# Final residual stage: the even column blocks now keep their bare products in DRAM, and the input rows, the add and the row squares move to the reload

A Trainium2 kernel in Tile, reviewed for correctness before it was run.

## The reference

~~~python
import math
import jax, jax.numpy as jnp
from jax import lax
import numpy as np
D_MODEL = 2048
BATCH = 1
SEQ = 512
DEPTH = 1
NORM_EPS = 1e-6
N_BRANCH = 4
BRANCH_WIDTH = D_MODEL // 2
NUM_BUCKETS = 32
MAX_DISTANCE = 128
A_QK_DIM = 64
A_V_DIM = 2 * A_QK_DIM
A_HEADS = BRANCH_WIDTH // A_V_DIM
A_WIDTH = A_HEADS * A_V_DIM
Q_BLOCK = 128
B_HEAD_DIM = 64
B_HEADS = BRANCH_WIDTH // B_HEAD_DIM
B_KV_HEADS = B_HEADS // 4
B_WIDTH = B_HEADS * B_HEAD_DIM
WINDOW = 128
C_HEAD_DIM = 64
C_HEADS = BRANCH_WIDTH // C_HEAD_DIM
C_WIDTH = C_HEADS * C_HEAD_DIM
C_GROUPS = 2
C_STATE = 128
C_CONV = 4
CHUNK = 128
C_CONV_CH = C_WIDTH + 2 * C_GROUPS * C_STATE
D_WIDTH = BRANCH_WIDTH
D_CONV = 31
IN_SPLITS = (
    2 * A_HEADS * A_QK_DIM, 2 * A_HEADS * A_QK_DIM, A_WIDTH, A_WIDTH,
    B_WIDTH, B_KV_HEADS * B_HEAD_DIM, B_KV_HEADS * B_HEAD_DIM, B_WIDTH,
    C_CONV_CH, C_HEADS, C_WIDTH,
    2 * D_WIDTH, D_WIDTH,
    N_BRANCH * D_MODEL,
)
N_IN = sum(IN_SPLITS)
kernel_name = "hybrid_diffattn_swa_ssd_conformer"
def _split_points():
    pts, acc = [], 0
    for n in IN_SPLITS[:-1]:
        acc += n
        pts.append(acc)
    return pts
def rms_norm(x, w):
    xf = x.astype(jnp.float32)
    y = xf * lax.rsqrt(jnp.mean(xf * xf, axis=-1, keepdims=True) + NORM_EPS)
    return (y * w.astype(jnp.float32)).astype(x.dtype)
def layer_norm(x, w, b):
    xf = x.astype(jnp.float32)
    mu = jnp.mean(xf, axis=-1, keepdims=True)
    xc = xf - mu
    var = jnp.mean(xc * xc, axis=-1, keepdims=True)
    y = xc * lax.rsqrt(var + NORM_EPS) * w.astype(jnp.float32) + b.astype(jnp.float32)
    return y.astype(x.dtype)
def causal_depthwise_conv(x, w, b):
    k = w.shape[0]
    y = lax.conv_general_dilated(
        x, w[:, None, :].astype(x.dtype), window_strides=(1,), padding=[(k - 1, 0)],
        dimension_numbers=("NWC", "WIO", "NWC"), feature_group_count=x.shape[-1])
    return y + b.astype(x.dtype)
def t5_bucket(dist):
    n = jnp.maximum(dist, 0)
    max_exact = NUM_BUCKETS // 2
    nf = jnp.maximum(n, 1).astype(jnp.float32)
    large = max_exact + (jnp.log(nf / max_exact) / math.log(MAX_DISTANCE / max_exact)
                         * (NUM_BUCKETS - max_exact)).astype(jnp.int32)
    large = jnp.minimum(large, NUM_BUCKETS - 1)
    return jnp.where(n < max_exact, n, large)
def diff_attention(q, k, v, lam, lam_init, subln_w, bias_table):
    b, s = q.shape[:2]
    nblk = s // Q_BLOCK
    q_blocks = (q * (A_QK_DIM ** -0.5)).reshape(
        b, nblk, Q_BLOCK, A_HEADS, 2, A_QK_DIM).swapaxes(0, 1)
    k_pos = jnp.arange(s)
    def block(args):
        qb, start = args
        q_pos = start + jnp.arange(Q_BLOCK)
        dist = q_pos[:, None] - k_pos[None, :]
        bias = bias_table[t5_bucket(dist)].astype(jnp.float32)
        bias = jnp.where((dist >= 0)[..., None], bias, -jnp.inf).transpose(2, 0, 1)
        logits = jnp.einsum("bqhmd,bkhmd->bhmqk", qb, k).astype(jnp.float32) + bias[:, None]
        p = jax.nn.softmax(logits, axis=-1)
        a = (p[:, :, 0] - lam * p[:, :, 1]).astype(v.dtype)
        return jnp.einsum("bhqk,bkhe->bqhe", a, v)
    starts = jnp.arange(nblk) * Q_BLOCK
    out = lax.map(block, (q_blocks, starts))
    out = out.swapaxes(0, 1).reshape(b, s, A_HEADS, A_V_DIM)
    out = rms_norm(out, subln_w) * (1.0 - lam_init)
    return out.reshape(b, s, A_WIDTH)
def sliding_window_attention(q, k, v, sinks, bias_table):
    b, s = q.shape[:2]
    nb = s // WINDOW
    g = B_HEADS // B_KV_HEADS
    qb = (q * (B_HEAD_DIM ** -0.5)).reshape(b, nb, WINDOW, B_KV_HEADS, g, B_HEAD_DIM)
    def band(t):
        tb = t.reshape(b, nb, WINDOW, B_KV_HEADS, B_HEAD_DIM)
        prev = jnp.concatenate([jnp.zeros_like(tb[:, :1]), tb[:, :-1]], axis=1)
        return jnp.concatenate([prev, tb], axis=2)
    kb, vb = band(k), band(v)
    qi = jnp.arange(WINDOW)[:, None]
    kj = jnp.arange(2 * WINDOW)[None, :]
    dist = WINDOW + qi - kj
    k_pos = jnp.arange(nb)[:, None, None] * WINDOW - WINDOW + kj
    valid = (dist >= 0) & (dist < WINDOW) & (k_pos >= 0)
    bias = bias_table[t5_bucket(dist)].astype(jnp.float32)
    bias = bias.transpose(2, 0, 1).reshape(B_KV_HEADS, g, WINDOW, 2 * WINDOW)
    logits = jnp.einsum("bnqhgd,bnkhd->bnhgqk", qb, kb).astype(jnp.float32) + bias
    logits = jnp.where(valid[:, None, None], logits, -jnp.inf)
    sink = sinks.reshape(B_KV_HEADS, g).astype(jnp.float32)[:, :, None, None]
    sink = jnp.broadcast_to(sink, logits.shape[:-1] + (1,))
    p = jax.nn.softmax(jnp.concatenate([logits, sink], axis=-1), axis=-1)[..., :-1]
    out = jnp.einsum("bnhgqk,bnkhd->bnqhgd", p.astype(vb.dtype), vb)
    return out.reshape(b, s, B_WIDTH)
def ssd_mixer(xbc, dt_raw, z, conv_w, conv_b, dt_bias, a_log, d_skip, norm_w):
    b, s, _ = xbc.shape
    xbc = jax.nn.silu(causal_depthwise_conv(xbc, conv_w, conv_b))
    xs, bm, cm = jnp.split(xbc, [C_WIDTH, C_WIDTH + C_GROUPS * C_STATE], axis=-1)
    nc = s // CHUNK
    e = C_HEADS // C_GROUPS
    x = xs.reshape(b, nc, CHUNK, C_GROUPS, e, C_HEAD_DIM)
    bm = bm.reshape(b, nc, CHUNK, C_GROUPS, C_STATE)
    cm = cm.reshape(b, nc, CHUNK, C_GROUPS, C_STATE)
    dt = jax.nn.softplus((dt_raw + dt_bias).astype(jnp.float32))
    a = -jnp.exp(a_log.astype(jnp.float32))
    dt_c = dt.reshape(b, nc, CHUNK, C_GROUPS, e)
    a_cum = jnp.cumsum((dt_c * a.reshape(C_GROUPS, e)).transpose(0, 3, 4, 1, 2), axis=-1)
    xdt = x * dt_c[..., None].astype(x.dtype)
    seg = a_cum[..., :, None] - a_cum[..., None, :]
    causal = jnp.tril(jnp.ones((CHUNK, CHUNK), dtype=bool))
    decay = jnp.exp(jnp.where(causal, seg, -jnp.inf)).astype(x.dtype)
    cb = jnp.einsum("bclgn,bcsgn->bgcls", cm, bm)
    y_diag = jnp.einsum("bgcls,bgecls,bcsgep->bclgep", cb, decay, xdt)
    decay_states = jnp.exp(a_cum[..., -1:] - a_cum).astype(x.dtype)
    states = jnp.einsum("bclgn,bgecl,bclgep->bcgepn", bm, decay_states, xdt)
    chunk_decay = jnp.exp(a_cum[..., -1]).astype(x.dtype)
    def step(h, inp):
        dec, st = inp
        return dec[..., None, None] * h + st, h
    h0 = jnp.zeros_like(states[:, 0])
    _, prev = lax.scan(step, h0, (jnp.moveaxis(chunk_decay, -1, 0), jnp.moveaxis(states, 1, 0)))
    prev = jnp.moveaxis(prev, 0, 1)
    y_off = jnp.einsum("bclgn,bcgepn,bgecl->bclgep", cm, prev, jnp.exp(a_cum).astype(x.dtype))
    y = (y_diag + y_off + x * d_skip.reshape(C_GROUPS, e)[..., None].astype(x.dtype))
    y = y.reshape(b, s, C_WIDTH)
    yg = (y * jax.nn.silu(z)).reshape(b, s, C_GROUPS, C_WIDTH // C_GROUPS)
    return rms_norm(yg, norm_w.reshape(C_GROUPS, -1)).reshape(b, s, C_WIDTH)
def conformer_conv(glu_in, conv_w, conv_b, ln_w, ln_b):
    val, gate = jnp.split(glu_in, 2, axis=-1)
    h = val * jax.nn.sigmoid(gate)
    h = causal_depthwise_conv(h, conv_w, conv_b)
    h = layer_norm(h, ln_w, ln_b)
    return jax.nn.silu(h)
def setup_inputs(seed: int = 0) -> dict:
    key = jax.random.key(seed)
    ks = jax.random.split(key, 24)
    f32 = jnp.float32
    nrm = lambda k, shape, sc: jax.random.normal(k, shape, f32) * sc
    dt = jnp.exp(jax.random.uniform(ks[8], (DEPTH, C_HEADS), f32,
                                    minval=math.log(1e-3), maxval=math.log(1e-1)))
    return {
        "x": nrm(ks[0], (BATCH, SEQ, D_MODEL), 1.0),
        "norm_w": 1.0 + nrm(ks[1], (DEPTH, D_MODEL), 0.02),
        "w_in": nrm(ks[2], (DEPTH, D_MODEL, N_IN), D_MODEL ** -0.5),
        "diff_lambda": nrm(ks[3], (DEPTH, 4, A_QK_DIM), 0.1),
        "diff_subln_w": 1.0 + nrm(ks[4], (DEPTH, A_V_DIM), 0.02),
        "swa_sinks": nrm(ks[5], (DEPTH, B_HEADS), 0.5),
        "ssd_conv_w": nrm(ks[6], (DEPTH, C_CONV, C_CONV_CH), C_CONV ** -0.5),
        "ssd_conv_b": nrm(ks[7], (DEPTH, C_CONV_CH), 0.02),
        "ssd_dt_bias": dt + jnp.log(-jnp.expm1(-dt)),
        "ssd_a_log": jnp.log(jax.random.uniform(ks[9], (DEPTH, C_HEADS), f32, minval=1.0, maxval=16.0)),
        "ssd_d": 1.0 + nrm(ks[10], (DEPTH, C_HEADS), 0.02),
        "ssd_norm_w": 1.0 + nrm(ks[11], (DEPTH, C_WIDTH), 0.02),
        "conf_conv_w": nrm(ks[12], (DEPTH, D_CONV, D_WIDTH), D_CONV ** -0.5),
        "conf_conv_b": nrm(ks[13], (DEPTH, D_WIDTH), 0.02),
        "conf_ln_w": 1.0 + nrm(ks[14], (DEPTH, D_WIDTH), 0.02),
        "conf_ln_b": nrm(ks[15], (DEPTH, D_WIDTH), 0.02),
        "w_branch": nrm(ks[16], (DEPTH, N_BRANCH, BRANCH_WIDTH, D_MODEL), BRANCH_WIDTH ** -0.5),
        "w_out": nrm(ks[17], (DEPTH, D_MODEL, D_MODEL), D_MODEL ** -0.5),
        "rel_bias": nrm(ks[18], (NUM_BUCKETS, A_HEADS + B_HEADS), 0.5),
        "final_norm_w": 1.0 + nrm(ks[19], (D_MODEL,), 0.02),
    }
def reference(x, norm_w, w_in, diff_lambda, diff_subln_w, swa_sinks, ssd_conv_w, ssd_conv_b,
              ssd_dt_bias, ssd_a_log, ssd_d, ssd_norm_w, conf_conv_w, conf_conv_b, conf_ln_w,
              conf_ln_b, w_branch, w_out, rel_bias, final_norm_w):
    b, s, _ = x.shape
    bias_a = rel_bias[:, :A_HEADS]
    bias_b = rel_bias[:, A_HEADS:]
    for l in range(DEPTH):
        h = rms_norm(x, norm_w[l])
        proj = jnp.einsum("bsd,dn->bsn", h, w_in[l])
        (aq, ak, av, ag, bq, bk, bv, bg, cxbc, cdt, cz, dglu, dg, mg) = jnp.split(
            proj, _split_points(), axis=-1)
        lam_init = 0.8 - 0.6 * math.exp(-0.3 * l)
        lq1, lk1, lq2, lk2 = (diff_lambda[l, i].astype(jnp.float32) for i in range(4))
        lam = jnp.exp(jnp.sum(lq1 * lk1)) - jnp.exp(jnp.sum(lq2 * lk2)) + lam_init
        ya = diff_attention(aq.reshape(b, s, A_HEADS, 2, A_QK_DIM),
                            ak.reshape(b, s, A_HEADS, 2, A_QK_DIM),
                            av.reshape(b, s, A_HEADS, A_V_DIM),
                            lam, lam_init, diff_subln_w[l], bias_a)
        ya = ya * jax.nn.silu(ag)
        g = B_HEADS // B_KV_HEADS
        yb = sliding_window_attention(bq.reshape(b, s, B_KV_HEADS, g, B_HEAD_DIM),
                                      bk.reshape(b, s, B_KV_HEADS, B_HEAD_DIM),
                                      bv.reshape(b, s, B_KV_HEADS, B_HEAD_DIM),
                                      swa_sinks[l], bias_b)
        yb = yb * jax.nn.silu(bg)
        yc = ssd_mixer(cxbc, cdt, cz, ssd_conv_w[l], ssd_conv_b[l], ssd_dt_bias[l],
                       ssd_a_log[l], ssd_d[l], ssd_norm_w[l])
        yd = conformer_conv(dglu, conf_conv_w[l], conf_conv_b[l], conf_ln_w[l], conf_ln_b[l])
        yd = yd * jax.nn.silu(dg)
        branches = jnp.stack([ya, yb, yc, yd], axis=2)
        up = jnp.einsum("bsir,ird->bsid", branches, w_branch[l])
        gates = jax.nn.sigmoid(mg.reshape(b, s, N_BRANCH, D_MODEL))
        merged = jnp.sum(gates * up, axis=2)
        x = x + jnp.einsum("bsd,de->bse", merged, w_out[l])
    return rms_norm(x, final_norm_w)
_first_inputs = setup_inputs
def setup_inputs(seed=0):
    import zlib
    import numpy as np
    out = dict(_first_inputs(seed))
    spreads = {}
    factors = {'norm_w': 3.084,
     'diff_lambda': 8.0,
     'diff_subln_w': 32.849,
     'swa_sinks': 64.0,
     'ssd_conv_b': 24.864,
     'ssd_d': 64.0,
     'ssd_norm_w': 48.176,
     'conf_conv_b': 8.0,
     'conf_ln_w': 38.49,
     'conf_ln_b': 37.737,
     'final_norm_w': 8.477}
    for name, (base, spread) in spreads.items():
        noise = np.random.default_rng([zlib.crc32(name.encode()), seed]).standard_normal(out[name].shape)
        drawn = base * np.exp(spread * noise) if base else spread * noise
        out[name] = __import__('jax').numpy.asarray(drawn.astype(out[name].dtype))
    for name, factor in factors.items():
        out[name] = (out[name] * factor).astype(out[name].dtype)
    return out
_narrow_inputs = setup_inputs
def setup_inputs(seed=0):
    out = dict(_narrow_inputs(seed))
    wider = {'diff_subln_w': 5.29,
     'ssd_d': 12.0,
     'ssd_norm_w': 6.09,
     'conf_ln_w': 5.32,
     'conf_ln_b': 5.32,
     'final_norm_w': 3.27}
    for name, times in wider.items():
        mean = out[name].mean()
        out[name] = (mean + times * (out[name] - mean)).astype(out[name].dtype)
    return out
_drawn_inputs = setup_inputs
def setup_inputs(seed=0):
    import zlib
    import numpy as np
    out = dict(_drawn_inputs(seed))
    spreads = {}
    factors = {}
    for name, (base, spread) in spreads.items():
        noise = np.random.default_rng([zlib.crc32(name.encode()), seed]).standard_normal(out[name].shape)
        drawn = base * np.exp(spread * noise) if base else spread * noise
        out[name] = __import__('jax').numpy.asarray(drawn.astype(out[name].dtype))
    for name, factor in factors.items():
        out[name] = (out[name] * factor).astype(out[name].dtype)
    return out
~~~

## The kernel before

This version passed the check below.

Parts that the change does not touch are left out, as marked.

~~~python
import math
from contextlib import ExitStack
import numpy as np
import concourse.bass as bass
import concourse.tile as tile
from concourse import mybir
from concourse._compat import with_exitstack
from concourse.masks import make_identity, make_upper_triangular
F32 = mybir.dt.float32
F32R = mybir.dt.float32r
AF = mybir.ActivationFunctionType
ALU = mybir.AluOpType
AX = mybir.AxisListType
PSUM = bass.MemoryType.PSUM
DRAM = bass.MemoryType.DRAM
P = 128
S = 512
D = 2048
NT = S // P
KT = D // P
BW = 1024
NB = BW // P
EPS = 1e-6
BIG = -1e30
LAM_INIT = 0.8 - 0.6 * math.exp(-0.3 * 0)
AQ, AK, AV, AG = 0, 1024, 2048, 3072
BQ, BK, BV, BG = 4096, 5120, 5376, 5632
CX, CB, CC = 6656, 7680, 7936
CDT, CZ = 8192, 8208
DV, DGT, DG = 9232, 10256, 11280
MG = 12304
N_IN = MG + 4 * D
KH = KT // 2
NGATE = 4 * D // (2 * S)
NGROUP = NGATE + 1
BRANCHES = (2, 3, 0, 1)
EARLY = (CB, CC, CB + P, CC + P, CX, CX + P)
PLA = 6
TCKW = {"schedule_with_timeline_sim": True}
# ... lines 40 to 97 left out
def hybrid_trunk(ctx, tc, x, norm_w, w_in, diff_lambda, diff_subln_w, swa_sinks, ssd_conv_w,
# ... lines 99 to 101 left out
    V, A, G, T = nc.vector, nc.scalar, nc.gpsimd, nc.tensor
    pools = {}
    def open_pool(name, bufs=1, side="left", **kw):
        pools[name] = tc.tile_pool(name=name, bufs=bufs, side=side, reuse_waits="tile", **kw)
# ... lines 106 to 109 left out
    const = ctx.enter_context(tc.tile_pool(name="const", bufs=1, side="left"))
    sp = ctx.enter_context(tc.tile_pool(name="sp", bufs=4, side="left"))
    ps = ctx.enter_context(tc.tile_pool(name="ps", bufs=1, space=PSUM))
    dram = ctx.enter_context(tc.tile_pool(name="dram", bufs=1, space=DRAM))
# ... lines 114 to 122 left out
    def acc_tile():
        return ps.tile([P, S], F32, tag="acc", bufs=3, name="acc")
    def tr_tile():
        return ps.tile([P, S], F32, tag="tr", bufs=2, name="tr")
    def s_tile(m):
        return ps.tile([P, S], F32, tag=f"s{m}", name=f"s{m}")
    def o_tile():
        return ps.tile([P, S], F32, tag="o", name="o")
    def tmp(n=S):
        return tp.tile([P, S], F32, tag="t", name="t")[:, :n]
    def early(n=S):
        return tp.tile([P, 516], F32, tag="ev", name="ev")[:, :n]
    def keep(tag):
        return yp.tile([P, S], F32, tag=tag, name="keep_" + tag)
    def hold(dt=F32):
        return tp.tile([P, S], dt, tag="hd", bufs=6, name="hd")
    def split(src, hi, lo):
        A.copy(hi, src)
        V.tensor_tensor(lo, src, hi.bitcast(F32), op=ALU.subtract)
    ph = next_phase("start")
    nwr = tmp(P)
    nc.scalar.dma_start(nwr[:KT], bass.AP(norm_w.tensor, norm_w.offset, [[P, KT], [1, P]]))
    ident = const.tile([P, P], F32, name="ident")
    make_identity(nc, ident)
    mhalf = const.tile([P, 8], F32, name="mhalf")
    G.memset(mhalf, -0.5)
    tri = const.tile([P, P], F32, name="tri")
    ones = const.tile([P, P], F32, name="ones")
    rows = tmp(3 * P).rearrange("p (a b) -> p a b", a=3)
    def pow_rstd(dst, src, n, scale):
        u = sp.tile([P, 8], F32, tag="pw", name="pw")
        V.tensor_scalar(u[:, :n], src, scale, EPS, op0=ALU.mult, op1=ALU.add)
        G.tensor_tensor(dst, u[:, :n], mhalf[:, :n], op=ALU.pow)
    def row_of_tokens(cols4):
        pt = tr_tile()
# ... lines 158 to 178 left out
    def halves_of(sh, *srcs, tag="w"):
        hi = (wp if tag == "w" else mgw).tile(sh, F32R, tag=tag + "h", name="wh")
        lo = (wp if tag == "w" else mgw).tile(sh, F32R, tag=tag + "l", name="wl")
        if len(srcs) == 1:
            A.copy(hi, srcs[0])
            V.tensor_tensor(lo, srcs[0], hi.bitcast(F32), op=ALU.subtract)
        else:
            for j, src in enumerate(srcs):
                A.copy(hi[:, j], src)
            for j, src in enumerate(srcs):
                V.tensor_tensor(lo[:, j], src, hi[:, j].bitcast(F32), op=ALU.subtract)
        return hi, lo
    def strassen_piece(key):
# ... lines 192 to 195 left out
        if key[0] == "s1":
            k = key[3]
            if k % 2 == 0:
                y = mgw.tile(sh, F32, tag="vr", name="vr")
                nc.sync.dma_start(y, wv[:, KH + k:KH + k + 2, n2:n2 + S])
                t2s[st, gi, k // 2] = (mgt.tile(sh, F32, tag="t2", name="t2"), y)
            t2, y = t2s[st, gi, k // 2]
            x = wp.tile(sh, F32, tag="wr", name="wr")
# ... lines 204 to 217 left out
        if key[0] == "s0":
            x = wp.tile(sh, F32, tag="wr", name="wr")
            nc.sync.dma_start(x, wv[:, r * KH + 2 * kp:r * KH + 2 * kp + 2, n1:n1 + S])
            return halves_of(sh, x)
        if r == 1 and gi == 0:
            x = wp.tile(sh, F32, tag="wr", name="wr")
# ... lines 224 to 229 left out
        x = wp.tile(sh, F32, tag="wr", name="wr")
# ... lines 231 to 235 left out
    def make_piece(i):
# ... lines 237 to 248 left out
        raw = wp.tile(sh, F32, tag="wr", name="wr")
        nc.sync.dma_start(raw, src)
        hi = wp.tile(sh, F32R, tag="wh", name="wh")
        lo = wp.tile(sh, F32R, tag="wl", name="wl")
        A.copy(hi, raw)
        V.tensor_tensor(lo, raw, hi.bitcast(F32), op=ALU.subtract)
        pieces[i] = (hi, lo)
# ... lines 256 to 264 left out
    nwc = const.tile([P, KT], F32, name="nwc")
# ... lines 266 to 268 left out
    hhq = [hp.tile([P, 4, S], F32R, tag="hh", name="hh") for _ in range(4)]
    hlq = [hp.tile([P, 4, S], F32R, tag="hl", name="hl") for _ in range(4)]
    hh = [hhq[k // 4][:, k % 4, :] for k in range(KT)]
    hl = [hlq[k // 4][:, k % 4, :] for k in range(KT)]
    ssq = const.tile([P, NT, 4], F32, name="ssq")
    rst = const.tile([P, NT], F32, name="rst")
    rb = const.tile([P, S], F32, name="rb")
    xv = x[0].rearrange("(t p) c -> p t c", p=P)
    xt = []
    def load_x(q):
        xq = []
        for a in range(2):
            xa = ph.tile([P, 2, S], F32, tag="x", bufs=8, name="xt")
            nc.sync.dma_start(xa, xv[:, 2 * a:2 * a + 2, q * S:(q + 1) * S])
            xq += [xa[:, 0], xa[:, 1]]
        xt.append(xq)
    first = [acc_tile(), acc_tile()]
    cyc = [lambda: s_tile(0), lambda: s_tile(1), tr_tile, tr_tile, o_tile]
# ... lines 287 to 292 left out
    for k in range(KT):
# ... lines 294 to 302 left out
        V.scalar_tensor_tensor(hl[k], pt, nwc[:, k:k + 1], hh[k].bitcast(F32), op0=ALU.mult, op1=ALU.subtract)
        junk = tmp()
        xc = xt[q][k % 4]
        if k % 2 == 0:
            A.activation(junk, xc, AF.Square, accum_out=ssq[:, k % 4, q:q + 1])
        else:
            V.tensor_tensor_reduce(junk, xc, xc, 1.0, 0.0, ALU.mult, ALU.add, ssq[:, k % 4, q:q + 1])
        for n in range(2):
            wh, wl = pieces[k // 8 * 2 + n]
# ... lines 312 to 316 left out
    sst = const.tile([P, NT], F32, name="sst")
# ... lines 318 to 322 left out
    def bcast_row(ap, n, name):
        t = const.tile([P, n], F32, name=name)
        nc.sync.dma_start(t, bass.AP(ap.tensor, ap.offset, [[0, P], [1, n]]))
        return t
    VR = [("cb", ssd_conv_b, 12), ("fb", conf_conv_b, 8), ("lw", conf_ln_w, 8),
# ... lines 328 to 333 left out
    NV = base
# ... lines 335 to 337 left out
    cols = const.tile([P, NV + 248], F32, name="cols")
# ... lines 339 to 347 left out
    def gemm(acc, keys, xs):
        n = 0
        last = len(keys) * 8 - 1
        for key in keys:
            wh, wl = next_piece(key)
            for k in range(8):
                xh, xl = xs[n]
                T.matmul(acc, lhsT=wh[:, k, :], rhs=xh, start=(n == 0), stop=False)
                T.matmul(acc, lhsT=wh[:, k, :], rhs=xl, start=False, stop=False)
                T.matmul(acc, lhsT=wl[:, k, :], rhs=xh, start=False, stop=(n == last))
                n += 1
    hx = list(zip(hh, hl))
    def proj(c, bank=None):
        acc = bank() if bank else acc_tile()
        gemm(acc, [("p", c, 0), ("p", c, 1)], hx)
        return acc
    gate_d = dram.tile([4, NT, P, D], F32, name="gate_d")
    val_d = dram.tile([NT, P, BW], F32, name="val_d")
    y_d = dram.tile([4, NB, P, S], F32, name="y_d")
    raw_d = dram.tile([len(EARLY), P, S], F32, name="raw_d")
    silu_d = dram.tile([3, NB, P, S], F32, name="silu_d")
    a21_d = dram.tile([2, KH // 2, P, 2, S // 2], F32R, name="a21_d")
    H2 = S // 2
    close_pool(phase.pop(), "tp")
    sab = open_pool("sab")
    mgw = open_pool("mgw", 2, "right")
    mgt = open_pool("mgt", 4, "right")
    mge = open_pool("mge", 3, "right")
    state["limit"] = first_up
    sums, aq = {}, {"h": (hhq, hlq)}
    for n in (1, 2, 3):
        sh, sl = (sab.tile([P, KH, H2], F32R, name=f"s{n}{o}") for o in "hl")
        for kp in range(KH // 2):
            sums["h", n, kp] = sh[:, 2 * kp:2 * kp + 2], sl[:, 2 * kp:2 * kp + 2]
    def put(hi, lo, src):
        A.copy(hi, src)
        V.tensor_tensor(lo, src, hi.bitcast(F32), op=ALU.subtract)
    def whole(dst, hi, lo):
        V.tensor_tensor(dst, hi.bitcast(F32), lo.bitcast(F32), op=ALU.add)
    def make_sums(kp):
        x1, x2 = ev_pair(), ev_pair()
        q, rows2 = kp // 2, slice(kp % 2 * 2, kp % 2 * 2 + 2)
        whole(x1, hhq[q][:, rows2], hlq[q][:, rows2])
# ... lines 391 to 397 left out
    def make_s4(kp):
        x = ev_pair()
        q, rows2 = kp // 2, slice(kp % 2 * 2, kp % 2 * 2 + 2)
        for part, o in ((hhq, 0), (hlq, 1)):
# ... lines 402 to 406 left out
    def stat(st, n, k, t):
        if n == 4 and st == "h" or n == 3 and st == "m":
            return block(st, k, t, 1)
        c = slice(t * P, (t + 1) * P)
        if st == "m" and n < 3:
            c = slice((n - 1) * H2 + t * P, (n - 1) * H2 + (t + 1) * P)
            return [part[:, c] for part in sums["m", k]]
        return [part[:, k % 2, c] for part in sums[st, n, k // 2]]
    def block(st, k, t, half):
        c = slice(half * H2 + t * P, half * H2 + (t + 1) * P)
        return [part[k // 4][:, k % 4, c] for part in aq[st]]
    def mm3(acc, x, w, first, last):
        T.matmul(acc, lhsT=x[0], rhs=w[0], start=first, stop=False)
        T.matmul(acc, lhsT=x[0], rhs=w[1], start=False, stop=False)
        T.matmul(acc, lhsT=x[1], rhs=w[0], start=False, stop=last)
    def ev_pair():
        return mge.tile([P, 2, S], F32, tag="e", name="e")
    def gate_place(gi, half, right, a, last):
        d = a if a is not None and last else ev_pair()
        return [d[:, 0], d[:, 1]]
    def gate(gi, half, t, right, dst, a, bank, spare):
        tt = half * 2 + t
        src = bank
        if a is not None:
            V.tensor_tensor(dst, a, bank, op=ALU.add)
            src = dst
        if gi == NGATE:
            A.activation(dst, src, AF.Copy, scale=rst[:, tt:tt + 1])
            G.dma_start(val_d[tt][:, right * S:(right + 1) * S], dst)
            return
        n = gi % 2 * S + right * 2 * S
        A.activation(dst, src, AF.Sigmoid, scale=rst[:, tt:tt + 1])
        G.dma_start(gate_d[gi // 2, tt][:, n:n + S], dst)
    def early_proj(i, bank, dst):
        acc = proj(EARLY[i], bank) if bank else first[i]
        V.tensor_tensor(dst, acc, rb, op=ALU.mult)
        G.dma_start(raw_d[i], dst)
    def first_products(st, between):
        u2 = ev_pair()
        ba = [acc_tile(), acc_tile()]
        for r in range(2):
            for kp in range(KH // 2):
                wh, wl = next_piece(("s0", st, r, kp))
                for j in range(2):
                    k = 2 * kp + j
                    for t in range(2):
                        x = block(st, r * KH + k, t, 0)
                        for a, b in ((x[0], wh), (x[0], wl), (x[1], wh)):
                            T.matmul(ba[t], lhsT=a, rhs=b[:, j], start=(r == 0 and k == 0 and a is x[0] and b is wh),
                                     stop=(k == KH - 1 and a is x[1]), skip_group_check=True)
            if r == 0:
                for t in range(2):
                    A.copy(u2[:, t], ba[t])
        between(ba)
        return ba, u2
    def first_of_h(ba):
        make_sums(0)
        u = ev_pair()
        for t in range(2):
            gate(0, 0, t, 0, u[:, t], None, ba[t], None)
        for i in range(2, len(EARLY), 2):
            e = ev_pair()
            early_proj(i, o_tile, e[:, 0])
            early_proj(i + 1, tr_tile, e[:, 1])
            make_sums(i // 2)
        make_sums(3)
    def restore():
        for kp in range(KH // 2):
            for part, o in zip((hhq, hlq), range(2)):
                G.dma_start(part[kp // 2][:, kp % 2 * 2:kp % 2 * 2 + 2, H2:], a21_d[o, kp])
    def strassen(st, gi, place, finish, between, after_sums=None):
        if gi == 0:
            ba, u2 = first_products(st, between)
# ... lines 480 to 487 left out
        for k in range(KH):
            (xh, xl), (yh, yl) = next_piece(("s1", st, gi, k))
            ends = (k == 0, k == KH - 1)
            for bank, x, w in ((ba, lambda t: block(st, k, t, 0), (xh[0], xl[0])),
                               (bc, lambda t: stat(st, 2, k, t), (yh[:, 0], yl[:, 0])),
                               (bd, lambda t: stat(st, 3, k, t), (yh[:, 1], yl[:, 1])),
                               (bb, lambda t: stat(st, 1, k, t), (xh[1], xl[1]))):
                if w[0] is not None:
                    for t in range(2):
                        mm3(bank[t], x(t), w, *ends)
        if after_sums is not None:
            after_sums()
        if gi > 0:
            u2 = ev_pair()
            for t in range(2):
                A.copy(u2[:, t], ba[t])
        u3 = ev_pair()
        for t in range(2):
            V.tensor_tensor(u2[:, t], u2[:, t], bc[t], op=ALU.add)
# ... lines 507 to 512 left out
        for r in rest(st, gi):
            bank, a = (ba, bd, bb)[r], (u2 if r else None)
            d = place(gi, r % 2, r // 2, a, r == rest(st, gi)[-1])
            split_rows = (st, gi, r) == ("m", 1, 2)
            for kps in ([0], [1], [2, 3]) if split_rows else ([kp] for kp in range(KH // 2)):
                w = [next_piece(("s2", st, gi, r, kp)) for kp in kps]
                steps = [(i, j, t) for i in range(len(kps)) for j in range(2) for t in range(2)]
                for i, j, t in sorted(steps, key=lambda a: a[2]) if len(kps) > 1 else steps:
                    k, (wh, wl) = 2 * kps[i] + j, w[i]
                    x = stat(st, 4, k, t) if r == 2 else block(st, KH + k, t, r)
                    T.matmul(bank[t], lhsT=x[0], rhs=wh[:, j], start=False, stop=False, skip_group_check=True)
                    T.matmul(bank[t], lhsT=x[0], rhs=wl[:, j], start=False, stop=False, skip_group_check=True)
                    T.matmul(bank[t], lhsT=x[1], rhs=wh[:, j], start=False, stop=(k == KH - 1), skip_group_check=True)
            if (st, gi, r) == ("h", 0, 1):
                for kp in range(KH // 2):
                    make_s4(kp)
            if (st, gi) == ("h", NGROUP - 1) and r == 2:
                restore()
            for t in range(2):
                finish(gi, r % 2, t, r // 2, d[t], None if a is None else a[:, t], bank[t], bank[t])
    e = ev_pair()
    for i in range(2):
        early_proj(i, None, e[:, i])
    for gi in range(NGROUP):
        strassen("h", gi, gate_place, gate, first_of_h)
    close_pool("mge", "mgt", "mgw", "sab")
    yp = open_pool("yp", NB, "right")
    tp = open_pool("tp", 4, "right")
    ml = open_pool("ml", 2, "right")
    def silu_of(acc, dst):
        sg = early()
        V.tensor_tensor(dst, acc, rb, op=ALU.mult)
        A.activation(sg, dst, AF.Sigmoid)
        V.tensor_tensor(dst, dst, sg, op=ALU.mult)
    alog = bcast_row(ssd_a_log, 16, "alog")
    dtb = bcast_row(ssd_dt_bias, 16, "dtb")
    drow = bcast_row(ssd_d, 16, "drow")
    neg_a = const.tile([P, 16], F32, name="neg_a")
    dcol = const.tile([P, 8], F32, name="dcol")
    dt = const.tile([P, 4, 16], F32, name="dt")
    acum = const.tile([P, 64], F32, name="acum")
    cdec = const.tile([P, 4, 16], F32, name="cdec")
    sdec = const.tile([P, 4, 16], F32, name="sdec")
    acum_d = dram.tile([64, P], F32, name="acum_d")
    def load_dt():
        raw = early(KT * 16).rearrange("p (k c) -> p k c", k=KT)
        nc.sync.dma_start(raw, w_in_v[:, :, CDT:CDT + 16])
        w = ph.tile([P, KT, P], F32R, tag="se", bufs=2, name="dtw")
        A.copy(w[:, :, 0:16], raw)
        V.tensor_tensor(w[:, :, 16:32], raw, w[:, :, 0:16].bitcast(F32), op=ALU.subtract)
        A.copy(w[:, :, 32:P].rearrange("p k (c n) -> p k c n", n=16), raw.unsqueeze(2).to_broadcast([P, KT, 6, 16]))
        return w
    def do_dt(w):
# ... lines 566 to 575 left out
        lo = ph.tile([P, 64], F32, tag="d64", bufs=8, name="d64").rearrange("p (t c) -> p t c", t=NT)
        V.tensor_copy(lo, ptv[:, :, 16:32])
        v = ph.tile([P, 64], F32, tag="d64", bufs=8, name="d64").rearrange("p (t c) -> p t c", t=NT)
        V.tensor_tensor(v, ptv[:, :, 0:16], lo, op=ALU.add)
        V.tensor_tensor(v, v, dtb.unsqueeze(1).to_broadcast([P, NT, 16]), op=ALU.add)
        nabs = ph.tile([P, 64], F32, tag="d64", bufs=8, name="d64").rearrange("p (t c) -> p t c", t=NT)
        V.tensor_scalar(nabs, v, -1.0, None, op0=ALU.mult)
        V.tensor_tensor(nabs, nabs, v, op=ALU.min)
        u = ph.tile([P, 64], F32, tag="d64", bufs=8, name="d64").rearrange("p (t c) -> p t c", t=NT)
        A.activation(u, nabs, AF.Exp)
        den = ph.tile([P, 64], F32, tag="d64", bufs=8, name="d64").rearrange("p (t c) -> p t c", t=NT)
# ... lines 587 to 602 left out
        da = ph.tile([P, 64], F32, tag="d64", bufs=8, name="d64").rearrange("p (t c) -> p t c", t=NT)
# ... lines 604 to 619 left out
        for hf in range(2):
            V.tensor_copy(dcol[hf * 64:(hf + 1) * 64, :], dv[hf * 64:(hf + 1) * 64, :, hf])
    def conv4(c0, ch, dst):
        pad = early(S + 3)
        G.memset(pad[:, 0:3], 0.0)
# ... lines 625 to 633 left out
        A.activation(sg, c, AF.Sigmoid)
        V.tensor_tensor(dst, c, sg, op=ALU.mult)
    ph = next_phase("ssd")
    dtw = load_dt()
    for g in range(2):
        sz = []
        def gate_z():
            z = keep("yl")
            silu_of(proj(CZ + (g * 4 + len(sz)) * P), z)
            sz.append(z)
        bT, cT = hold(), hold()
        xT = []
# ... lines 646 to 651 left out
        for j in range(4):
            if g == 0 and j < 2:
                gate_z()
            xj = keep("yh")
            conv4(CX + (g * 4 + j) * P, g * 4 + j, xj)
            xT.append(xj)
        if g == 0:
            do_dt(dtw)
        dtg = dt[:, :, g * 8:(g + 1) * 8]
        xdt = ph.tile([P, NT, S], F32, tag="xdt", name="xdt")
        xdec = ph.tile([P, NT - 1, S], F32, tag="xdec", name="xdec")
# ... lines 663 to 675 left out
        for t in range(NT - 1):
            T.transpose(pt[:, t * P:(t + 1) * P], bT[:, t * P:(t + 1) * P], ident)
        A.copy(btok, pt[:, :3 * P])
        prev = [None] * NT
        pa = ml.tile([P, 2, S], F32, tag="ml", name="prev_a")
        pb = ml.tile([P, S], F32, tag="ml", name="prev_b")
# ... lines 682 to 695 left out
        for t in range(NT):
            se = ph.tile([P, 2, 8, P], F32, tag="se", bufs=2, name="se")
# ... lines 698 to 729 left out
        for j in range(4):
            V.tensor_tensor(xT[j], xT[j], sz[j], op=ALU.mult)
            if j == 0:
                A.activation(sqs, xT[j], AF.Square)
            else:
                sq = tmp()
                A.activation(sq, xT[j], AF.Square)
                G.tensor_tensor(sqs, sqs, sq, op=ALU.add)
        pt = tr_tile()
        for t in range(NT):
            T.matmul(pt[:, t:t + 1], lhsT=sqs[:, t * P:(t + 1) * P], rhs=ones[:, 0:1], start=True, stop=True)
        rs = sp.tile([P, 8], F32, tag="rs", name="rs")
# ... lines 742 to 754 left out
    for h in range(NB):
        vtok = keep("yh")
        G.dma_start(vtok.rearrange("p (t e) -> p t e", t=NT), val_d[:, :, h * P:(h + 1) * P].rearrange("t p e -> p t e"))
        vtoks.append(vtok)
    ph = next_phase("conv")
    cv = []
    csum = ph.tile([P, S], F32, tag="csum", name="csum")
# ... lines 762 to 765 left out
    def conv_taps(c, pad, y):
        def tap(j):
# ... lines 768 to 770 left out
            else:
                V.scalar_tensor_tensor(y, pad[:, j:j + S], w, y, op0=ALU.mult, op1=ALU.add)
            if j == 30 and c == 0:
                G.tensor_copy(csum, y)
            elif j == 30:
                G.tensor_tensor(csum, csum, y, op=ALU.add)
        return [lambda j=j: tap(j) for j in range(31)]
    for c in range(NB):
# ... lines 779 to 781 left out
        pad = ph.tile([P, 544], F32, tag="pad", bufs=3, name="pad")[:, :S + 30]
# ... lines 783 to 790 left out
        taps += conv_taps(c, pad, y)
        cv.append(y)
        stored_silu(0, c, DG)
        run_taps(8)
# ... lines 795 to 801 left out
    for c in range(NB):
        (G if c % 3 == 2 else V).tensor_tensor(cv[c], cv[c], mean, op=ALU.subtract)
        if c == 0:
            A.activation(csum, cv[c], AF.Square)
        else:
            sq = tmp()
            A.activation(sq, cv[c], AF.Square)
            V.tensor_tensor(csum, csum, sq, op=ALU.add)
    pt = tr_tile()
    for t in range(NT):
        T.matmul(pt[:, t:t + 1], lhsT=csum[:, t * P:(t + 1) * P], rhs=ones[:, 0:1], start=True, stop=True)
    rs = sp.tile([P, 8], F32, tag="rs", name="rs")
    pow_rstd(rs[:, :4], pt[:, :4], 4, 1.0 / BW)
    rd = row_of_tokens(rs)
    rbs = ph.tile([P, S], F32, tag="rbs", name="rbs")
    A.copy(rbs, rd)
    for j in range(2, 4):
        stored_silu(2, j, BG)
    for c in range(NB):
        sg = hold()
        G.dma_start(sg, silu_d[0, c])
        u = ph.tile([P, S], F32, tag="u", bufs=4, name="u")
        V.tensor_tensor(u, cv[c], rbs, op=ALU.mult)
        s2 = ph.tile([P, S], F32, tag="s2", bufs=4, name="s2")
# ... lines 826 to 831 left out
    rel = const.tile([P, 24], F32, name="rel")
    nc.sync.dma_start(rel[:32], rel_bias)
    nc.sync.dma_start(rel[32:34], ext)
    vec_d = dram.tile([24, 640], F32, name="vec_d")
# ... lines 836 to 851 left out
    def queries(acc, at):
        qs = []
        for m in range(2):
# ... lines 855 to 859 left out
            t = ph.tile([P, S], F32R, tag="qs", bufs=4, name="qs")
            A.copy(t[own], q[own])
            V.tensor_tensor(t[other], q[own], t[own].bitcast(F32), op=ALU.subtract)
            qs.append(t)
        return qs
    def keys(k, kk, kl):
        for m in range(2):
            own, other = halves(m)
            A.copy(kk[m][own], k[own])
            G.tensor_scalar(kk[m][other], k[own], 1.0, None, op0=ALU.mult)
            V.tensor_tensor(kl[m][own], k[own], kk[m][own].bitcast(F32), op=ALU.subtract)
            A.copy(kl[m][other], kl[m][own].bitcast(F32))
    def scores(dst, qs, i, kk, kl, k0, n):
        q = qs[:, i * P:(i + 1) * P]
        T.matmul(dst[:, :n], lhsT=q, rhs=kk[:, k0:k0 + n], start=True, stop=False)
        T.matmul(dst[:, :n], lhsT=q, rhs=kl[:, k0:k0 + n], start=False, stop=True)
    def toeplitz(dst, head, start, n):
        G.dma_start(dst, bass.AP(vec_d.tensor, vec_d.offset + head * 640 + start, [[1, P], [1, n]]))
    dl = tmp(256)
    G.dma_start(dl, bass.AP(diff_lambda.tensor, diff_lambda.offset, [[0, P], [1, 256]]))
# ... lines 880 to 882 left out
    l2 = const.tile([P, 2], F32, name="l2")
    V.tensor_reduce(l2, lp, axis=AX.X, op=ALU.add)
    A.activation(l2, l2, AF.Exp)
    nlam = const.tile([P, 1], F32, name="nlam")
    V.tensor_tensor(nlam, l2[:, 1:2], l2[:, 0:1], op=ALU.subtract)
    V.tensor_scalar(nlam, nlam, -LAM_INIT, None, op0=ALU.add)
    slw = const.tile([P, 1], F32, name="slw")
    V.tensor_scalar(slw, col("sl", 0), 1.0 - LAM_INIT, None, op0=ALU.mult)
    for h in range(8):
        tb = ph.tile([P, S], F32, tag="tb", bufs=2, name="tb")
# ... lines 893 to 902 left out
        ss = sp.tile([P, 8], F32, tag="ss", name="ss")
        for i in range(NT):
            n = (i + 1) * P
            mx = sp.tile([P, 2], F32, tag="mx", name="mx")
            sm = sp.tile([P, 2], F32, tag="sm", name="sm")
            pr = ph.tile([P, 2, S], F32, tag="pp", bufs=3, name="pr")[:, :, :n]
# ... lines 909 to 914 left out
            for m in range(2):
                A.activation(pr[:, m], pr[:, m], AF.Exp, bias=mx[:, m:m + 1], accum_out=sm[:, m:m + 1])
            V.reciprocal(sm, sm)
            V.tensor_tensor(sm[:, 1:2], sm[:, 1:2], nlam, op=ALU.mult)
# ... lines 919 to 923 left out
            aT = ph.tile([P, S], F32, tag="aT", bufs=3, name="aT")
            A.copy(aT[:, :n], pt[:, :n])
            for b in range(i + 1):
                T.matmul(po[:, i * P:(i + 1) * P], lhsT=aT[:, b * P:(b + 1) * P],
                         rhs=vtok[:, b * P:(b + 1) * P], start=(b == 0), stop=(b == i))
        on = tmp()
        for i in range(NT):
            A.activation(on[:, i * P:(i + 1) * P], po[:, i * P:(i + 1) * P], AF.Square,
                         accum_out=ss[:, i:i + 1])
        rs = sp.tile([P, 8], F32, tag="rs", name="rs")
        pow_rstd(rs[:, :4], ss[:, :4], 4, 1.0 / P)
# ... lines 935 to 944 left out
    for j in range(2):
        kk, kl = [yp.tile([P, S], F32R, tag="yh", name="kk") for _ in range(2)], [hold(F32R), hold(F32R)]
# ... lines 947 to 955 left out
        vk = keep("yh")
        A.copy(vk, pt)
        vt.append(vk)
    ph = next_phase("window")
    for j in range(8):
        tb = ph.tile([P, S], F32, tag="tb", bufs=2, name="tb")
# ... lines 962 to 973 left out
        for n in range(NT):
# ... lines 975 to 977 left out
            mx = sp.tile([P, 2], F32, tag="mx", name="mx")
            sm = sp.tile([P, 2], F32, tag="sm", name="sm")
            es = sp.tile([P, 2], F32, tag="es", name="es")
            p = ph.tile([P, S], F32, tag="pb", bufs=4, name="pb")
# ... lines 982 to 990 left out
            for m in range(2):
                pp = p[:, m * 256:m * 256 + nk]
                A.activation(pp, pp, AF.Exp, bias=mx[:, m:m + 1], accum_out=sm[:, m:m + 1])
            A.activation(es, es, AF.Exp)
            V.tensor_tensor(sm, sm, es, op=ALU.add)
# ... lines 996 to 1004 left out
            pT = ph.tile([P, S], F32, tag="aT", bufs=4, name="pT")
            A.copy(pT[:, :2 * nk], pt[:, :2 * nk])
            for m in range(2):
                for b in range(nb):
# ... lines 1009 to 1021 left out
    yq[1], yq[3] = open_pool("y1", 2), open_pool("y3", 2)
    gp = open_pool("gp", 2, "right")
    up = open_pool("up", 2, "right")
    sets = [[acc_tile, acc_tile, acc_tile, lambda: s_tile(0)], [lambda: s_tile(1), tr_tile, tr_tile, o_tile]]
    def load_y(bi):
        his = [yq[bi % 2].tile([P, 4, S], F32R, tag="y", name="yh") for _ in range(2)]
        los = [yq[2 + bi % 2].tile([P, 4, S], F32R, tag="y", name="yl") for _ in range(2)]
        for kp in range(NB // 2):
            raw = wp.tile([P, 2, S], F32, tag="wr", name="wr")
# ... lines 1031 to 1044 left out
    def merged_blocks(nb):
        mqh[nb] = (mx if nb > 1 else yq[0]).tile([P, 4, S], F32R, tag="mh" if nb > 1 else "y", name="mh")
        mql[nb] = (mx if nb > 1 else yq[2]).tile([P, 4, S], F32R, tag="ml" if nb > 1 else "y", name="ml")
# ... lines 1048 to 1050 left out
        if nb < 2:
            s3 = []
            for t in range(2):
                u = up.tile([P, S], F32, tag="u", name="u")
                V.tensor_tensor(u, own[t], own[2 + t], op=ALU.subtract)
                s3.append(u)
        for c in range(4):
            turn(nb, mqh[nb][:, c], mql[nb][:, c], [part(m, c) for m in (own[:2] + s3 if nb < 2 else own)])
# ... lines 1059 to 1064 left out
        for c in range(4):
            pair = [mp.tile([P, S], F32R, tag="m", name="sm") for _ in range(2)]
            sums["m", (nb - 2) * 4 + c] = pair
            turn(nb, *pair, [part(left[i], c) for i in (2, 3, 0, 1)])
        for t in range(2):
            V.tensor_tensor(own[t], own[t], left[t], op=ALU.subtract)
        for c in (0, 2):
            pair = [mp.tile([P, 2, S // 2], F32R, tag="m", name="sm") for _ in range(2)]
            sums["m", 4, (nb - 2) * 2 + c // 2] = pair
            turn(nb, *(o.rearrange("p j t -> p (j t)") for o in pair), [part(own[t], c + j) for j in range(2) for t in range(2)])
    ys = load_y(0)
    state["limit"] = first_m
    for bi, br in enumerate(BRANCHES):
        for nb in range(4):
            gt = gp.tile([P, NT, S], F32, tag="g", name="gt")
            G.dma_start(gt, gate_d[br, :, :, nb * S:(nb + 1) * S].rearrange("t p n -> p t n"))
            if nb == 1 and bi < 3:
                ys_next = load_y(bi + 1)
            accs = [bank() for bank in sets[nb % 2]]
            for k2 in range(NB // 2):
                wh, wl = next_piece(("u", br, nb, k2))
                for j in range(2):
                    k = 2 * k2 + j
                    for t in range(NT):
                        c = slice(t * P, (t + 1) * P)
                        mm3(accs[t], (ys[0][k // 4][:, k % 4, c], ys[1][k // 4][:, k % 4, c]),
                            (wh[:, j], wl[:, j]), k == 0, k == NB - 1)
            for t in range(NT):
                if bi == 0:
                    merged[t, nb] = mp.tile([P, S], F32, tag="m", name="m")
                    V.tensor_tensor(merged[t, nb], accs[t], gt[:, t], op=ALU.mult)
                else:
                    u = up.tile([P, S], F32, tag="u", name="u")
                    V.tensor_tensor(u, accs[t], gt[:, t], op=ALU.mult)
                    (V if bi == nb == 3 else G).tensor_tensor(merged[t, nb], merged[t, nb], u, op=ALU.add)
            if bi == 3:
                merged_blocks(nb)
        if bi < 3:
            ys = ys_next
    close_pool("up", "gp", "y3", "y1")
    mge = open_pool("mge", 3, "right")
    mgt = open_pool("mgt", 4, "right")
    mgw = open_pool("mgw", 2, "right")
    state["limit"] = len(seq)
    fs = const.tile([P, NT, 4], F32, name="fs")
    res_d = dram.tile([2, 2, P, 2, S], F32, name="res_d")
    xb = x[0].rearrange("(h t p) (e n) -> h e p t n", h=2, t=2, n=S)
    ob = out[0].rearrange("(t p) (e n) -> t e p n", p=P, n=S)
    ls = const.tile([P, NT], F32, name="ls")
    fw, res, parts = [], {}, {}
    def row_tiles():
        return [mp.tile([P, S], F32, tag="m", name="r") for _ in range(2)]
    def res_place(gi, half, right, a, last):
        if gi == 0:
            e = ev_pair()
            G.dma_start(e, xb[half, 2 * right])
            r = [e[:, 0], e[:, 1]]
        else:
            r = res[half, 1 + 2 * right] = row_tiles()
            for t in range(2):
                G.dma_start(r[t], xb[half, 1 + 2 * right][:, t])
        if a is not None:
            for t in range(2):
                V.tensor_tensor(r[t], r[t], a[:, t], op=ALU.add)
        return r
    def other_sums(half):
        last = 1 if half else 3
        for t in range(2):
            part = sp.tile([P, 1], F32, tag="fq", name="fq")
            rows_fs = fs[:, half * 2 + t, :]
            V.memset(rows_fs[:, last:last + 1], D * EPS)
            V.tensor_reduce(part, rows_fs, axis=AX.X, op=ALU.add)
            parts[half, t] = part
    def finish_row(half, t):
        last = 1 if half else 3
        fr = sp.tile([P, 1], F32, tag="fr", name="fr")
        V.tensor_scalar(fr, ls[:, half * 2 + t:half * 2 + t + 1], parts[half, t], 1.0 / D, op0=ALU.add, op1=ALU.mult)
        G.tensor_tensor(fr, fr, mhalf[:, :1], op=ALU.pow)
        for eb in (last, 0, 2, 4 - last):
            r = res[half, eb][t]
            if eb == last or half == 1:
                V.scalar_tensor_tensor(r, r, fr, fw[eb], op0=ALU.mult, op1=ALU.mult)
            elif eb == 2:
                V.tensor_scalar(r, r, fr, None, op0=ALU.mult)
            else:
                A.activation(r, r, AF.Copy, scale=fr)
            (nc.sync if eb % 2 else nc.scalar).dma_start(ob[half * 2 + t, eb], r)
    def residual(gi, half, t, right, dst, a, bank, spare):
        eb = gi + 2 * right
        tt = half * 2 + t
        final = gi == 1 and (half, right) in ((1, 0), (0, 1))
        if final and t == 0:
            other_sums(half)
        V.tensor_tensor(dst, dst, bank, op=ALU.add)
        A.activation(spare, dst, AF.Square, accum_out=ls[:, tt:tt + 1] if final else fs[:, tt, eb:eb + 1])
        if gi == 0:
            G.dma_start(res_d[half, right][:, t], dst)
        if final:
            finish_row(half, t)
        if (gi, half, right, t) == (1, 1, 0, 1):
            for e in (0, 2, 1):
                for r in res[0, e]:
                    V.tensor_tensor(r, r, fw[e], op=ALU.mult)
    def load_rest():
        close_pool("mgw")
        fin = open_pool("fin", 4, "right")
        for eb in range(4):
            f = fin.tile([P, S], F32, tag="f", name="fw")
            G.dma_start(f, bass.AP(final_norm_w.tensor, final_norm_w.offset + eb * S, [[0, P], [1, S]]))
            fw.append(f)
        for half in (1, 0):
            for right in range(2):
                r = res[half, 2 * right] = row_tiles()
                for t in range(2):
                    G.dma_start(r[t], res_d[half, right][:, t])
    def first_of_m(ba):
        d = res_place(0, 0, 0, None, False)
        for t in range(2):
            residual(0, 0, t, 0, d[t], None, ba[t], ba[t])
    strassen("m", 0, res_place, residual, first_of_m)
    strassen("m", 1, res_place, residual, None, load_rest)
    close_pool("fin", "mgt", "mge", "mp", "mx", "y2", "y0", "wp")
_INS = ["x", "norm_w", "w_in", "diff_lambda", "diff_subln_w", "swa_sinks", "ssd_conv_w", "ssd_conv_b",
        "ssd_dt_bias", "ssd_a_log", "ssd_d", "ssd_norm_w", "conf_conv_w", "conf_conv_b", "conf_ln_w",
        "conf_ln_b", "w_branch", "w_out", "rel_bias", "final_norm_w"]
_OUTS = [((1, 512, 2048), "float32")]
def shape_constants():
    buckets, exact, far = 32, 16, 128
    oh = np.zeros((34, 640), np.float32)
    for v in range(640):
        d = 511 - v
        if d < 0:
            oh[32, v] = 1.0
            continue
        if d < exact:
            b = d
        else:
            b = min(exact + int(math.log(d / exact) / math.log(far / exact) * (buckets - exact)), buckets - 1)
        oh[b, v] = 1.0
        if d >= 128:
            oh[33, v] = 1.0
    ext = np.zeros((2, 24), np.float32)
    ext[0, :] = BIG
    ext[1, 8:] = BIG
    return {"onehot": oh, "ext": ext}
def kernel(**inputs):
    import concourse.bacc as _bacc
    from concourse.bass_utils import run_bass_kernel_spmd as _run
    nc = _bacc.Bacc("TRN2", target_bir_lowering=False, num_devices=1)
    arrays, args = {}, []
    given = {n: np.ascontiguousarray(inputs[n]) for n in _INS}
    given.update(shape_constants())
    for name, a in given.items():
        arrays[f"in_{name}_dram"] = a
        args.append(nc.dram_tensor(f"in_{name}_dram", a.shape, mybir.dt.from_np(a.dtype), kind="ExternalInput").ap())
    for i, (shape, dtype) in enumerate(_OUTS):
        dt = mybir.dt.from_np(np.dtype(dtype))
        args.append(nc.dram_tensor(f"out_{i}_dram", shape, dt, kind="ExternalOutput").ap())
    with tile.TileContext(nc, **TCKW) as tc:
        hybrid_trunk(tc, *args)
    r = _run(nc, [arrays], core_ids=[0])
    return r.results[0]["out_0_dram"]
~~~

## The change

In the last projection, column blocks 0 and 2 no longer fetch the residual rows of `x` before their products finish. They are drained like the gate products and stored bare in `res_d`. Later the rows of `x` are loaded into the row tiles, the stored product is added by an accumulating DMA, and the sums of squares are taken from the result. The final norm weights are still loaded as soon as the weight-sum pool is free, while the row reload moves behind the second output of the second group, which takes staging work off the first group.

~~~diff
--- before.py
+++ after.py
@@ -1110,20 +1110,18 @@
     res_d = dram.tile([2, 2, P, 2, S], F32, name="res_d")
     xb = x[0].rearrange("(h t p) (e n) -> h e p t n", h=2, t=2, n=S)
     ob = out[0].rearrange("(t p) (e n) -> t e p n", p=P, n=S)
     ls = const.tile([P, NT], F32, name="ls")
-    fw, res, parts = [], {}, {}
+    fw, res, parts, fins = [], {}, {}, []
     def row_tiles():
         return [mp.tile([P, S], F32, tag="m", name="r") for _ in range(2)]
     def res_place(gi, half, right, a, last):
         if gi == 0:
-            e = ev_pair()
-            G.dma_start(e, xb[half, 2 * right])
-            r = [e[:, 0], e[:, 1]]
-        else:
-            r = res[half, 1 + 2 * right] = row_tiles()
-            for t in range(2):
-                G.dma_start(r[t], xb[half, 1 + 2 * right][:, t])
+            e = a if a is not None and last else ev_pair()
+            return [e[:, 0], e[:, 1]]
+        r = res[half, 1 + 2 * right] = row_tiles()
+        for t in range(2):
+            G.dma_start(r[t], xb[half, 1 + 2 * right][:, t])
         if a is not None:
             for t in range(2):
                 V.tensor_tensor(r[t], r[t], a[:, t], op=ALU.add)
         return r
@@ -1151,39 +1149,52 @@
             (nc.sync if eb % 2 else nc.scalar).dma_start(ob[half * 2 + t, eb], r)
     def residual(gi, half, t, right, dst, a, bank, spare):
         eb = gi + 2 * right
         tt = half * 2 + t
+        if gi == 0:
+            if a is None:
+                A.copy(dst, bank)
+            else:
+                V.tensor_tensor(dst, a, bank, op=ALU.add)
+            G.dma_start(res_d[half, right][:, t], dst)
+            return
         final = gi == 1 and (half, right) in ((1, 0), (0, 1))
         if final and t == 0:
             other_sums(half)
         V.tensor_tensor(dst, dst, bank, op=ALU.add)
         A.activation(spare, dst, AF.Square, accum_out=ls[:, tt:tt + 1] if final else fs[:, tt, eb:eb + 1])
-        if gi == 0:
-            G.dma_start(res_d[half, right][:, t], dst)
+        if (half, right, t) == (0, 0, 1):
+            load_rest()
         if final:
             finish_row(half, t)
         if (gi, half, right, t) == (1, 1, 0, 1):
             for e in (0, 2, 1):
                 for r in res[0, e]:
                     V.tensor_tensor(r, r, fw[e], op=ALU.mult)
-    def load_rest():
+    def load_weights():
         close_pool("mgw")
         fin = open_pool("fin", 4, "right")
+        fins.append(fin)
         for eb in range(4):
             f = fin.tile([P, S], F32, tag="f", name="fw")
             G.dma_start(f, bass.AP(final_norm_w.tensor, final_norm_w.offset + eb * S, [[0, P], [1, S]]))
             fw.append(f)
+    def load_rest():
         for half in (1, 0):
             for right in range(2):
                 r = res[half, 2 * right] = row_tiles()
                 for t in range(2):
-                    G.dma_start(r[t], res_d[half, right][:, t])
+                    tt = half * 2 + t
+                    G.dma_start(r[t], xb[half, 2 * right][:, t])
+                    G.dma_start(r[t], res_d[half, right][:, t], accum_op=ALU.add)
+                    junk = fins[0].tile([P, S], F32, tag="j", bufs=2, name="junk")
+                    A.activation(junk, r[t], AF.Square, accum_out=fs[:, tt, 2 * right:2 * right + 1])
     def first_of_m(ba):
         d = res_place(0, 0, 0, None, False)
         for t in range(2):
             residual(0, 0, t, 0, d[t], None, ba[t], ba[t])
     strassen("m", 0, res_place, residual, first_of_m)
-    strassen("m", 1, res_place, residual, None, load_rest)
+    strassen("m", 1, res_place, residual, None, load_weights)
     close_pool("fin", "mgt", "mge", "mp", "mx", "y2", "y0", "wp")
 _INS = ["x", "norm_w", "w_in", "diff_lambda", "diff_subln_w", "swa_sinks", "ssd_conv_w", "ssd_conv_b",
         "ssd_dt_bias", "ssd_a_log", "ssd_d", "ssd_norm_w", "conf_conv_w", "conf_conv_b", "conf_ln_w",
         "conf_ln_b", "w_branch", "w_out", "rel_bias", "final_norm_w"]
~~~

## The check

The check is the build for the chip, then a run in the instruction-level simulator with its race detector on. The run must end, and the outputs must be finite and agree with the reference within bounds. The ways it can end:

A. it passes
B. a data race: two accesses to the same memory (SBUF, PSUM or DRAM) that nothing orders, a PSUM bank conflict among them
C. a semaphore race: a wait that different increments can meet, or an increment or clear that is not ordered with a wait and can change what the wait sees
D. deadlock or hang: instructions wait on each other for ever, whether the build finds the cycle, the simulator stops, or the run times out
E. NaN or inf turns up in an output or on the way
F. wrong values: finite, but they differ from the reference by more than the check allows
G. a read of memory that was never written or still holds another tile's data, or an access out of bounds
H. the build refuses the kernel: no space, an operand or instruction that the hardware rules do not allow, or a check of the builder such as low-precision accumulation
I. the chip stops the program with an error

## The review, before the run

**Accumulating DMA (least trusted).** `load_rest` issues `G.dma_start(r[t], xb[half, 2 * right][:, t])` and then `G.dma_start(r[t], res_d[half, right][:, t], accum_op=ALU.add)`. The second DMA reads and rewrites what the first one writes. The Trainium skill's DMA page says a shared queue does not order two DMAs, so a completion wait is needed between them. Both name the same tile, so the write-after-write dependency makes Tile place that wait. `res_d` is also a tile, so its store from group 0 is ordered before this read, as in the old version.

The same page allows accumulation only from the GpSimd queue, which is used here, and describes it for SBUF destinations. Both sides are fp32 [128, 512], with each destination element named once. What remains open is how the builder treats `accum_op`, since no visible line used it before.

**Group 0 arithmetic.** `res_place` now has `gate_place`'s shape, and `residual` computes `dst = a + bank`, or a copy when `a` is None, as `gate` does. The same `strassen` body already runs this protocol for "h". For r=2, `dst` is `u2` itself, an exact in-place elementwise add. For r=1 a fresh pair is taken, so `u2` survives. `spare` is no longer written in group 0, and nothing reads it.

**`mge`, 3 slots.** Group 0 used to take a fresh pair for every output. It now takes no more than the gate path, which fits in three.

**Call order.** `split_rows` marks r=2 of group 1, and the multiply at (1,1,0,1) needs `res[0, 1]`. The order is therefore (1,1), (0,0), (1,0), (0,1). `load_rest` fires at (0,0,1), before `other_sums(1)`, before `finish_row(1, ...)`, and before the multiply over `res[0, 0]`, `res[0, 2]`, `res[0, 1]`. `load_weights` runs earlier, as `after_sums`, so `fins[0]` and `fw` exist. The early return for `gi == 0` keeps group 0 from triggering it.

**`fs` coverage.** Columns 0 and 2 of all four `tt` come from `load_rest`. Column 1 for half 0 and column 3 for half 1 come from group 1. The last column of each half is set by `V.memset(rows_fs[:, last:last + 1], D * EPS)`. Each of the 16 entries is written before its reduce, and the final squares go to `ls`.

**`mp` slots.** The sums hold 16 tiles for products 1 and 2, and 8 for product 4. Once nb=3 has built them, these 24 sum tiles are all held together, so the pool must have at least 24 slots. After the s1 loop of group 1, 16 are released, leaving at least 16 free. The row tiles still total 16, now taken in the order 2, 2, 8, 2, 2. None has to wait for an output store, so no slot cycle appears.

**`fin` space.** Four `f` tiles take 8 KiB per partition and two `j` tiles add 4 KiB, 12 KiB in all. `fin` replaces `mgw`, whose `vr` tag alone is 2 × 4 KiB, with high and low tags as well in `halves_of`. If those have the same [P, 2, S] shape, about 24 KiB is freed. The region was the last opened on the right, and `reuse_waits="tile"` orders first writes against its old readers.

**In-place row updates.** `A.activation(junk, r[t], AF.Square, ...)` reads `r[t]` after the accumulate and before the multiply by `fw[e]`; both orders are tile dependencies on `r[t]`. The two `junk` slots are write-only and rotate.

**Indices and numerics.** `xb[half, 2 * right][:, t]` and `res_d[half, right][:, t]` are both [P, S] for block `2 * right`. The sum is the same fp32 sum with the terms regrouped.

**Python scoping.** `residual` names `load_rest` before its definition, but the first call comes after it.

Chances: A 86%, B 4%, C 1%, D 2%, E 1%, F 2%, G 1%, H 3%, I 0%.
Forecast: A.

## The result

The version passed the check. It also gave the right result on a Trainium2 chip.

## Which parts matter

Each of these was run through the same check:

- the change without its part at lines 1119 to 1125 (from `e = ev_pair()`) of the kernel before: passed the check
- the change without its part at lines 1179 to 1185 (from `G.dma_start(r[t], res_d[half, right][:, t])`) of the kernel before: was refused by the build ("IndexError: list index out of range /   line 1192, in hybrid_trunk: strassen("m", 1, res_place, residual, None, load_rest) /   line 532, in strassen: finish(gi, r % 2, t, r // 2, d[t], None if a is None else a[:, t], bank[t], bank[t])")

## Why

The version passed, and it also gave the right result on the chip. What follows reads the mechanism from the code and weighs it against the two runs with a part left out.

**The accumulating reload.** Three transfers form a chain. Group 0 stores with `G.dma_start(res_d[half, right][:, t], dst)`. `load_rest` then issues `G.dma_start(r[t], xb[half, 2 * right][:, t])` and `G.dma_start(r[t], res_d[half, right][:, t], accum_op=ALU.add)`.

The Trainium skill's "DMA: Bandwidth & Descriptors" says an accumulate reads its destination and writes it later, and that a shared queue does not order two DMAs. The second transfer therefore needs the first one's completion. `res_d` and `r[t]` are pool tiles, so both overlaps are visible dependencies, and the framework places the waits. All of group 0 is traced before `strassen("m", 1, ...)`, so the store also precedes the read in program order. The race detector was on and the values agreed. An accumulate with no wait on the `xb` load could lose either write (not run).

**Group 0 drain.** `A.copy(dst, bank)` and `V.tensor_tensor(dst, a, bank, op=ALU.add)` overwrite `dst` without reading its old contents, apart from the case where `dst` is `a`. The first partial run decides this. With the old `res_place`, `x` is still loaded into the pair and `a` is added there, but the drain then overwrites it, and that run passed. The `res_place` edit therefore removes wasted work and is not needed for the result. The run also shows that a fresh pair per group 0 output fits in `mge`. Had `residual` kept `V.tensor_tensor(dst, dst, bank, op=ALU.add)` for group 0 beside the new `res_place`, it would have read a pair with no `x` in it (not run).

**Call order.** `load_rest` needs `fins[0]`, and `finish_row` needs `fw`. Both are filled by `load_weights`, handed to group 1 as `after_sums`, which `strassen` calls before any group 1 output. The second partial run restores the old reload and again passes `load_rest` as `after_sums`. `load_weights` is then never called and `fw` stays empty. The build stopped with "IndexError: list index out of range", reached through `finish`. The innermost frame is not printed; in the visible code the first use of the empty list is `fw[eb]` in `finish_row`.

The early `return` for `gi == 0` matters for the same reason. Without it, the test `(half, right, t) == (0, 0, 1)` would be met in group 0 through `first_of_m`, while `fins` is still empty (not run).

**Row sums.** `other_sums` reduces four columns of `fs` per row tile. Columns 0 and 2 now come from the `junk` activation in `load_rest`. One odd column comes from group 1, and the last is set by `V.memset(rows_fs[:, last:last + 1], D * EPS)`. The square of `r[t]` is traced after the accumulate and before the multiply by `fw[e]`, so it sees the plain residual sum. Squaring the bare product instead would give finite but wrong row scales (not run).

**Space.** `fin` gains two slots of 2 KiB per partition and stands where `mgw` was closed. The build accepted it.

**Not settled.** The second partial run failed on the empty list, so it says nothing about the accumulating transfer alone. No run removed its ordering or moved the square. The sizes of `mp` and the body of `rest` are in lines left out.

## On a chip

The Trainium skill's DMA page says an accumulate reads its destination and writes it later with nothing holding the bytes in between, so a simulator pass leaves open whether the waits cover real completion on the DMA engines. The reported Trainium2 run gave the right result, which supports those waits, but nothing shown says how many runs were made.

## The review in hindsight

The forecast was right. The deciding step was treating the reload as a chain over named tiles: "Both name the same tile, so the write-after-write dependency makes Tile place that wait." The race detector and the chip result agree with it.

The step "`load_weights` runs earlier, as `after_sums`, so `fins[0]` and `fw` exist" was the other one that mattered. The second partial run broke exactly that condition and was refused by the build.

The doubt about how the builder treats `accum_op` was fairly kept open, since no visible line used it before; the build accepted it.

The review could have gone one step further on group 0. It compared the new `res_place` with `gate_place`, but did not note that the new drain overwrites `dst` whatever it held. That would have shown the `res_place` edit to be a saving rather than a condition for the result, as the first partial run confirmed. This is an omission and not an error.

## What to carry to other kernels

When an add is moved from an engine into an accumulating DMA, check that the transfer filling the destination has completed before the accumulate starts, since a shared queue does not order them. Check also that every reader of the sum waits for the accumulate to complete. When one callback is split in two, trace the Python call order: each list that the later part indexes must already be filled by the earlier part. For each edited helper, ask whether its product is read or overwritten, which separates edits needed for the result from those that only save work.
